# A change to a kernel

A Trainium2 kernel in Tile. Each change is traced through the code before it is run; then its result is given, and at the end why.

## The inputs

From the reference program:

~~~python
D_MODEL = 1024
BATCH = 1
SEQ = 512
DEPTH = 1
HEAD_DIM = 64
GDN_HEADS = 6
GDN_CONV = 4
GDN_CHUNK = 64
GDN_WIDTH = GDN_HEADS * HEAD_DIM
NSA_HEADS = 6
NSA_KV_HEADS = 2
NSA_GROUP = NSA_HEADS // NSA_KV_HEADS
NSA_WIDTH = NSA_HEADS * HEAD_DIM
NSA_KV_WIDTH = NSA_KV_HEADS * HEAD_DIM
CMP_LEN = 32
CMP_STRIDE = 16
CMP_HIDDEN = 256
SEL_BLOCK = 64
SEL_TOPK = 16
WINDOW = 512
Q_BLOCK = 128
FORCED_SCORE = 1e4
POOL_WINDOWS = (2, 4, 8, 16)
POOL_GROUP_DIM = 64
POOL_WIDTH = 4 * POOL_GROUP_DIM
D_MIX = GDN_WIDTH + NSA_WIDTH + POOL_WIDTH
IN_SPLITS = (3 * GDN_WIDTH, GDN_WIDTH, GDN_HEADS, GDN_HEADS, NSA_WIDTH, 6 * NSA_KV_WIDTH, 3 * NSA_HEADS, POOL_WIDTH)
D_IN = 3 * GDN_WIDTH + GDN_WIDTH + GDN_HEADS + GDN_HEADS + NSA_WIDTH + 6 * NSA_KV_WIDTH + 3 * NSA_HEADS + POOL_WIDTH
D_FF = 4 * D_MODEL
EPS = 1e-6
kernel_name = "hymba_gdn_nsa_pool_hybrid"
_drawn_inputs = setup_inputs
def setup_inputs(seed: int = 0) -> dict:
    key = jax.random.key(seed)
    keys = jax.random.split(key, 20)
    nrm = lambda k, shape, s: jax.random.normal(k, shape, jnp.float32) * s
    L = DEPTH
    x = nrm(keys[0], (BATCH, SEQ, D_MODEL), 1.0)
    norm_mix = 1.0 + nrm(keys[1], (L, D_MODEL), 0.02)
    w_in = nrm(keys[2], (L, D_MODEL, D_IN), D_MODEL ** -0.5)
    conv_w = nrm(keys[3], (L, GDN_CONV, 3 * GDN_WIDTH), GDN_CONV ** -0.5)
    a_log = jnp.log(jax.random.uniform(keys[4], (L, GDN_HEADS), jnp.float32, 1.0, 16.0))
    dt = jnp.exp(jax.random.uniform(keys[5], (L, GDN_HEADS), jnp.float32, math.log(1e-3), math.log(1e-1)))
    dt_bias = dt + jnp.log(-jnp.expm1(-dt))
    gdn_norm = 1.0 + nrm(keys[6], (L, HEAD_DIM), 0.02)
    nsa_q_norm = 1.0 + nrm(keys[7], (L, HEAD_DIM), 0.02)
    nsa_k_norm = 1.0 + nrm(keys[8], (L, 3, HEAD_DIM), 0.02)
    cmp_pos = nrm(keys[9], (L, 2, CMP_LEN, HEAD_DIM), 0.1)
    cmp_w1 = nrm(keys[10], (L, 2, CMP_LEN * HEAD_DIM, CMP_HIDDEN), (CMP_LEN * HEAD_DIM) ** -0.5)
    cmp_w2 = nrm(keys[11], (L, 2, CMP_HIDDEN, HEAD_DIM), CMP_HIDDEN ** -0.5)
    pool_w = nrm(keys[12], (L, len(POOL_WINDOWS), POOL_GROUP_DIM, POOL_GROUP_DIM), POOL_GROUP_DIM ** -0.5)
    pool_scale = 1.0 + nrm(keys[13], (L, POOL_WIDTH), 0.1)
    w_out = nrm(keys[14], (L, D_MIX, D_MODEL), (2 * DEPTH * D_MIX) ** -0.5)
    norm_ffn = 1.0 + nrm(keys[15], (L, D_MODEL), 0.02)
    w_ffn1 = nrm(keys[16], (L, D_MODEL, D_FF), D_MODEL ** -0.5)
    w_ffn2 = nrm(keys[17], (L, D_FF, D_MODEL), (2 * DEPTH * D_FF) ** -0.5)
    return {"x": x, "norm_mix": norm_mix, "w_in": w_in, "conv_w": conv_w, "a_log": a_log, "dt_bias": dt_bias,
            "gdn_norm": gdn_norm, "nsa_q_norm": nsa_q_norm, "nsa_k_norm": nsa_k_norm, "cmp_pos": cmp_pos,
            "cmp_w1": cmp_w1, "cmp_w2": cmp_w2, "pool_w": pool_w, "pool_scale": pool_scale, "w_out": w_out,
            "norm_ffn": norm_ffn, "w_ffn1": w_ffn1, "w_ffn2": w_ffn2}
def setup_inputs(seed=0):
    import zlib
    import numpy as np
    out = dict(_drawn_inputs(seed))
    spreads = {}
    factors = {'norm_mix': 4.423,
     'gdn_norm': 8.0,
     'nsa_q_norm': 8.0,
     'nsa_k_norm': 8.0,
     'cmp_pos': 11.716,
     'norm_ffn': 12.618,
     'pool_scale': 3.847}
    for name, (base, spread) in spreads.items():
        noise = np.random.default_rng([zlib.crc32(name.encode()), seed]).standard_normal(out[name].shape)
        drawn = base * np.exp(spread * noise) if base else spread * noise
        out[name] = __import__('jax').numpy.asarray(drawn.astype(out[name].dtype))
    for name, factor in factors.items():
        out[name] = (out[name] * factor).astype(out[name].dtype)
    return out
~~~

## The kernel

This version passes the check below. Parts that the changes do not touch are left out, as marked.

~~~python
from contextlib import ExitStack
import concourse.bass as bass
import concourse.tile as tile
from concourse import mybir
from concourse.bass import ts
from concourse.masks import make_identity
from concourse._compat import with_exitstack
F32 = mybir.dt.float32
F32R = mybir.dt.float32r
BF16 = mybir.dt.bfloat16
F16 = mybir.dt.float16
U16 = mybir.dt.uint16
I32 = mybir.dt.int32
AF = mybir.ActivationFunctionType
ALU = mybir.AluOpType
AX = mybir.AxisListType
PSUM = bass.MemoryType.PSUM
P = 128
T = 512
D = 1024
NT = T // P
KC = D // P
DFF = 4096
H = 6
HD = 64
NEG = -1e30
EPS = 1e-6
def f32v(ap):
    return ap.bitcast(F32)
@with_exitstack
def trunk_kernel(ctx, tc, x, norm_mix, w_in, conv_w, a_log, dt_bias, gdn_norm, nsa_q_norm, nsa_k_norm,
                 cmp_pos, cmp_w1, cmp_w2, pool_w, pool_scale, w_out, norm_ffn, w_ffn1, w_ffn2, out, dbg=None):
    nc = tc.nc
    V, S, G, PE, SY = nc.vector, nc.scalar, nc.gpsimd, nc.tensor, nc.sync
    def pool(name, bufs, side="left", space=None, reuse="tile"):
        kw = {} if space is None else {"space": space}
        return tc.tile_pool(name=name, bufs=bufs, side=side, reuse_waits=reuse, **kw)
    cst = ctx.enter_context(pool("cst", 1))
    sml = ctx.enter_context(pool("sml", 2))
    bank = ctx.enter_context(pool("bank", 1, space=PSUM))
    _n = [0]
    def nm(s):
        _n[0] += 1
        return f"{s}{_n[0]}"
    def banks(*ids):
        c = [0]
        def get():
            b_ = ids[c[0] % len(ids)]
            c[0] += 1
            return bank.tile([P, 512], F32, tag=f"b{b_}", name=nm("ps"))
        return get
    pm, pg, pa, pn = banks(0, 1, 2, 3), banks(4, 5, 6), banks(6), banks(7)
    def ctile(shape, dt, name):
        return cst.tile(shape, dt, tag=name, name=name)
# ... lines 55 to 61 left out
    xt = [xin.tile([P, D], F32, tag=f"x{i}", name=f"x{i}") for i in range(NT)]
    gmix = xin.tile([P, D], F32, tag="gmix", name="gmix")
# ... lines 64 to 67 left out
    ident = ctile([P, P], F32, "ident")
# ... lines 69 to 71 left out
    def bc(ap, name, n):
        t = ctile([P, n], F32, name)
        S.dma_start(t, ap.partition_broadcast(P))
        return t
    def rsqrt(y, a, n, p=P):
        V.tensor_single_scalar(y.bitcast(I32), a.bitcast(I32), 1, ALU.logical_shift_right)
        V.tensor_scalar(y.bitcast(I32), y.bitcast(I32), -1.0, float(0x5F3759DF), ALU.mult, ALU.add)
        V.tensor_scalar(a, a, -0.5, None, ALU.mult)
        t = sml.tile([P, n], F32, tag=f"rs{n}", name=nm("rs"))[:p]
        for _ in range(3):
            V.tensor_tensor(t, y, y, ALU.mult)
            V.tensor_tensor(t, t, a, ALU.mult)
            V.scalar_tensor_tensor(y, t, 1.5, y, ALU.add, ALU.mult)
    def load_half(parts, eng=None, pl_=None, tag=""):
        n = sum(v.shape[-1] for _, v in parts)
        pl_ = pl_ or wsp
        r = pl_.tile([P, 4, n], F32, tag="raw" + tag, name=nm("raw"))
        hi = pl_.tile([P, 4, n], F32R, tag="hi" + tag, name=nm("hi"))
        lo = pl_.tile([P, 4, n], F32R, tag="lo" + tag, name=nm("lo"))
        for c0, v in parts:
            SY.dma_start(r[:, :, c0:c0 + v.shape[-1]], v.rearrange("(k p) n -> p k n", p=P))
        S.copy(hi, r)
        (eng or V).tensor_tensor(lo, r, f32v(hi), ALU.subtract)
        return hi, lo
    def mm3(ps, ah, al, bh, bl, start, stop):
        PE.matmul(ps, ah, bh, start=start, stop=False)
        PE.matmul(ps, ah, bl, start=False, stop=False)
        PE.matmul(ps, al, bh, start=False, stop=stop)
    def split_rows(dst_h, dst_l, ps):
        S.copy(dst_h, ps)
        V.tensor_tensor(dst_l, ps, f32v(dst_h), ALU.subtract)
    def norm_transpose(src, gain, hh, hl, i, scr):
        ss = sml.tile([P, 1], F32, tag="ss1", name=nm("ss"))
        S.activation(scr, src, AF.Square, accum_out=ss)
        V.tensor_scalar(ss, ss, 1.0 / D, EPS, ALU.mult, ALU.add)
        r = sml.tile([P, 1], F32, tag="r1", name=nm("r"))
        rsqrt(r, ss, 1)
        V.scalar_tensor_tensor(scr, src, r, gain, ALU.mult, ALU.mult)
        for q in range(KC // 4):
            ps = pg()
            for k in range(4):
                PE.transpose(ps[:, ts(k, P)], scr[:, ts(4 * q + k, P)], ident)
            p3 = ps.rearrange("p (k t) -> p k t", k=4)
            split_rows(hh[:, 4 * q:4 * q + 4, ts(i, P)], hl[:, 4 * q:4 * q + 4, ts(i, P)], p3)
    hTh = hTp.tile([P, KC, T], F32R, tag="hTh", name="hTh")
    hTl = hTp.tile([P, KC, T], F32R, tag="hTl", name="hTl")
    win = w_in[0]
    slab_a = ([], [])
    for q in range(2):
        rows = slice(512 * q, 512 * q + 512)
        hl = load_half([(0, win[rows, 1536:1804]), (268, win[rows, 2700:2718])], G, xin, f"a{q}")
        for k in range(4):
            for c in range(2):
                slab_a[c].append(hl[c][:, k])
    for i in range(NT):
        scr = xin.tile([P, D], F32, tag="scr", name=nm("scr"), bufs=2)
# ... lines 128 to 133 left out
    ps = pn()
    PE.transpose(ps[:, :70], vrow, ident[:70, :70])
    vT = ctile([P, 70], F32, "vT")
    V.tensor_copy(vT, ps[:, :70])
# ... lines 138 to 144 left out
    gk_b = ctile([P, 3, HD], F32, "gk_b")
    V.tensor_tensor(gk_b, kn_b.rearrange("p (a d) -> p a d", a=3), qn_b.unsqueeze(1).to_broadcast([P, 3, HD]),
                    ALU.mult)
    gnh = ctile([P, HD], F32, "gnh")
    V.tensor_scalar(gnh, gn_b, 0.5, None, ALU.mult)
    def block_mask(name, cond_pattern):
        t = ctile([P, P], F32, name)
        G.memset(t, 1.0)
        step, base, mult = cond_pattern
        G.affine_select(t, t, [[step, P]], ALU.is_ge, 0.0, base=base, channel_multiplier=mult)
        G.memset(t[0:64, 64:128], 0.0)
        G.memset(t[64:128, 0:64], 0.0)
        return t
    sgt = block_mask("sgt", (-1, -1, 1))
    sle = block_mask("sle", (1, 0, -1))
    id2 = ctile([P, 64], F32, "id2")
    le64 = ctile([P, 64], F32, "le64")
    lvf = xin.tile([P, 6, 64], F32, tag="lvf", name="lvf")
    lv = ctile([P, 6, 64], U16, "lv")
    id16 = ctile([P, 64], F16, "id16")
    for p in range(2):
        h = slice(64 * p, 64 * p + 64)
        V.tensor_copy(id2[h], ident[h, h])
        G.tensor_copy(le64[h], sle[h, h])
    for m in range(6):
        n = 1 << m
        G.memset(lvf[:, m], 0.0)
        for p in range(2):
            h = slice(64 * p, 64 * p + 64)
            v = lvf[h, m].rearrange("p (b t) -> p b t", t=2 * n)[:, :, 0:n]
            G.memset(v, 1.0)
            G.affine_select(v, v, [[-2 * n, 32 // n], [0, n]], ALU.is_ge, 0.0, base=-n, channel_multiplier=1)
            G.affine_select(v, v, [[2 * n, 32 // n], [0, n]], ALU.is_ge, 0.0, base=2 * n - 1, channel_multiplier=-1)
    V.tensor_copy(lv, lvf)
    V.tensor_copy(id16, id2)
    blk1 = ctile([P, P], F32, "blk1")
    G.memset(blk1, 0.0)
    for p in range(2):
        G.memset(blk1[64 * p:64 * p + 64, 64 * p:64 * p + 64], 1.0)
    negf = xin.tile([P, P], F32, tag="negf", name="negf")
    G.memset(negf, 0.0)
    G.affine_select(negf, negf, [[-1, P]], ALU.is_ge, NEG, base=0, channel_multiplier=1)
    lt64 = ctile([P, 64], F32, "lt64")
    nm64 = ctile([P, 64], BF16, "nm64")
    V.tensor_tensor(lt64, le64, id2, ALU.subtract)
    V.tensor_scalar(nm64, le64, -NEG, NEG, ALU.mult, ALU.add)
    negb = ctile([P, P], BF16, "negb")
    G.tensor_copy(negb, negf)
    ngc = xin.tile([P, NT, 32], F32, tag="ngc", name="ngc")
    G.memset(ngc, 0.0)
    G.affine_select(ngc, ngc, [[P, NT], [-16, 32]], ALU.is_ge, NEG, base=-31, channel_multiplier=1)
# ... lines 196 to 200 left out
    G.affine_select(vld, vld, [[0, 1]], ALU.is_ge, 0.0, base=-31, channel_multiplier=1)
    rcp = ctile([P, 16], F32, "rcp")
    G.iota(rcp, [[1, 16]], base=1, channel_multiplier=0, allow_small_or_imprecise_dtypes=True)
    V.reciprocal(rcp, rcp)
    yTh, yTl = [None] * KC, [None] * KC
    def y_tiles(p_, cs):
        for c in cs:
            yTh[c] = p_.tile([P, T], F32R, tag=f"yTh{c}", name=f"yTh{c}")
            yTl[c] = p_.tile([P, T], F32R, tag=f"yTl{c}", name=f"yTl{c}")
# ... lines 210 to 212 left out
    gdp = gd.enter_context(pool("gd", 1))
    halves = [slice(0, 64), slice(64, 128)]
    BA = ctile([P, NT, 12], F32, "BA")
    gate = ctile([P, NT, 18], F32, "gate")
    XT = nsp.tile([P, 14, T], F32R, tag="XT", name="XT")
    Vt = nsp.tile([P, NT, 4, HD], F32, tag="Vt", name="Vt")
    VC = nsp.tile([96, 2, HD], F32, tag="VC", name="VC")
    KCT = nsp.tile([P, 2, 64], F32R, tag="KCT", name="KCT")
    kr = gdp.tile([P, NT, H, HD], F32, tag="kr", name="kr")
    qr = gdp.tile([P, NT, H, HD], F32, tag="qr", name="qr")
    vb = gdp.tile([P, NT, H, HD], F32, tag="vb", name="vb")
    zt = gdp.tile([P, NT, H, HD], F32, tag="zt", name="zt")
    def heads(ap, n):
        return ap.rearrange("p (h d) -> p h d", h=n)
    for i in range(NT):
        ps = pm()
        for k in range(KC):
            mm3(ps[:, :286], hTh[:, k, ts(i, P)], hTl[:, k, ts(i, P)], slab_a[0][k], slab_a[1][k],
                k == 0, k == KC - 1)
        S.copy(BA[:, i, :], ps[:, 0:12])
        S.copy(zt[:, i, 0:4], heads(ps[:, 12:268], 4))
        S.activation(gate[:, i, :], ps[:, 268:286], AF.Tanh, scale=0.5)
    V.tensor_scalar(gate, gate, 0.5, 0.5, ALU.mult, ALU.add)
    xes.close()
    tmp = rgt0.enter_context(pool("tmp", 2, side="right"))
    cse = ExitStack()
    cmp_ = cse.enter_context(pool("cmp", 1, side="right"))
    def chunks(parts):
        for q in range(2):
            hi, lo = load_half([(c0, v[512 * q:512 * q + 512]) for c0, v in parts])
            for k in range(4):
                yield 4 * q + k, hi[:, k], lo[:, k]
    def proj_tok(parts):
        pss = [pm() for _ in range(2)]
        for k, wh, wl in chunks(parts):
            for i in range(NT):
                d = pss[i // 2][:, 256 * (i % 2):256 * (i % 2) + 256]
                for n_, (a_, w_) in enumerate(((hTh, wh), (hTh, wl), (hTl, wh))):
                    PE.matmul(d, a_[:, k, ts(i, P)], w_, start=(k == 0 and n_ == 0 and i % 2 == 0),
                              stop=(k == KC - 1 and n_ == 2 and i % 2 == 1), skip_group_check=True)
        return [ps.rearrange("p (i n) -> p i n", i=2) for ps in pss]
    def proj_feat(cols):
        pss = [pm() for _ in cols]
        for k, wh, wl in chunks([(P * f, win[:, c:c + P]) for f, c in enumerate(cols)]
                                if len(cols) == 1 or cols[1] != cols[0] + P else [(0, win[:, cols[0]:cols[0] + 2 * P])]):
            for f, ps in enumerate(pss):
                mm3(ps, wh[:, ts(f, P)], wl[:, ts(f, P)], hTh[:, k, :], hTl[:, k, :], k == 0, k == KC - 1)
        return pss
    Fs = {}
    for a, ps in enumerate(proj_feat((1932, 2060))):
        for kv in range(2):
            F = cmp_.tile([P, 528], F32, tag="F", bufs=4, name=f"F{a}{kv}")
            G.memset(F[:, 504:528], 0.0)
            src = ps[64 * kv:64 * kv + 64]
            S.copy(F[0:64, 0:512], src)
            S.copy(F[64:128, 0:511], src[:, 1:512])
            Fs[a, kv] = F
    sp = ctile([P, NT, 12], F32, "sp")
    sp_e = ctile([P, NT, 12], F32, "sp_e")
    sp_u = ctile([P, NT, 12], F32, "sp_u")
    V.tensor_scalar(BA[:, :, 0:6], BA[:, :, 0:6], -1.0, None, ALU.mult)
    V.tensor_tensor(BA[:, :, 6:12], BA[:, :, 6:12], dt_b.unsqueeze(1).to_broadcast([P, NT, H]), ALU.add)
    V.scalar_tensor_tensor(sp_e, BA, -1.0, BA, ALU.mult, ALU.min)
    S.activation(sp_e, sp_e, AF.Exp)
    V.tensor_scalar(sp_u, sp_e, 1.0, None, ALU.add)
    S.activation(sp, sp_u, AF.Ln)
    V.tensor_scalar(sp_u, sp_u, -1.0, None, ALU.add)
    V.tensor_tensor(sp_e, sp_e, sp_u, ALU.subtract)
    V.tensor_tensor(sp, sp, sp_e, ALU.add)
    V.scalar_tensor_tensor(sp, BA, 0.0, sp, ALU.max, ALU.add)
    sbt = ctile([P, NT, H], F32, "sbt")
    S.activation(sbt, sp[:, :, 0:6], AF.Exp, scale=-0.5)
    ea = ctile([P, H], F32, "ea")
    S.activation(ea, al_b, AF.Exp)
    g = ctile([P, NT, H], F32, "g")
    V.scalar_tensor_tensor(g, sp[:, :, 6:12], -1.0, ea.unsqueeze(1).to_broadcast([P, NT, H]), ALU.mult, ALU.mult)
    g2 = g.rearrange("p i h -> p (i h)")
    gsc = pg()
    for n_, m_ in enumerate((sle, sgt, blk1)):
        PE.matmul(gsc[:, 24 * n_:24 * n_ + 24], m_, g2, start=True, stop=True)
    egc = ctile([P, 3, NT, H], F32, "egc")
    S.activation(egc.rearrange("p a i h -> p (a i h)"), gsc[:, 0:72], AF.Exp)
    ssk = ctile([P, NT, H], F32, "ssk")
    ssq = ctile([P, NT, H], F32, "ssq")
    def conv(kind, j, ps):
        t0 = {"q": 0, "k": 3, "v": 6}[kind] + j
        acc = tmp.tile([P, T], F32, tag="acc", name=nm("acc"))
        S.activation(acc, ps, AF.Copy, scale=cwT[:, 27 + t0:28 + t0])
        for sh in range(1, 4):
            c = 9 * (3 - sh) + t0
            V.scalar_tensor_tensor(acc[:, sh:], ps[:, :T - sh], cwT[:, c:c + 1], acc[:, sh:], ALU.mult, ALU.add)
        th = tmp.tile([P, T], F32, tag="th", name=nm("th"))
        S.activation(th, acc, AF.Tanh)
        V.scalar_tensor_tensor(acc, th, 1.0, acc, ALU.add, ALU.mult)
        tp = pg()
        for i in range(NT):
            PE.transpose(tp[:, ts(i, P)], acc[:, ts(i, P)], ident)
        t4 = tp.rearrange("p (i h d) -> p i h d", i=NT, h=2)
        hs = slice(2 * j, 2 * j + 2)
        if kind == "v":
            V.tensor_tensor(vb[:, :, hs, :], t4, sbt[:, :, hs].unsqueeze(3).to_broadcast([P, NT, 2, HD]), ALU.mult)
            return
        dst, ss = (kr, ssk) if kind == "k" else (qr, ssq)
        S.copy(dst[:, :, hs, :], t4)
        S.activation(th, tp, AF.Square)
        V.tensor_reduce(ss[:, :, hs], th.rearrange("p (i h d) -> p i h d", i=NT, h=2), AX.X, ALU.add)
    def unit_norm(kind):
        ss, dst = (ssk, kr) if kind == "k" else (ssq, qr)
        V.tensor_scalar(ss, ss, EPS, None, ALU.add)
        rs = ctile([P, NT, H], F32, f"rs{kind}")
        rsqrt(rs.rearrange("p i h -> p (i h)"), ss.rearrange("p i h -> p (i h)"), 24)
        if kind == "k":
            V.tensor_tensor(rs, rs, sbt, ALU.mult)
        else:
            V.tensor_scalar(rs, rs, 0.125, None, ALU.mult)
        for i in range(NT):
            G.tensor_tensor(dst[:, i], dst[:, i], rs[:, i].unsqueeze(2).to_broadcast([P, H, HD]), ALU.mult)
    def prep_heads(src, kg, qn, dst):
        n = len(dst)
        X = [tmp.tile([P, 2, 4, P], F32, tag="X", name=nm("X")) for _ in range(2)]
        for b in range(2):
            scr = tmp.tile([P, 2, 4, HD], F32, tag="th", name=nm("qks"))
            s_ = scr[:, :, 0:n]
            ss = sml.tile([P, 2, n], F32, tag=f"ssp{n}", name=nm("ss"))
            r = sml.tile([P, 2, n], F32, tag=f"rp{n}", name=nm("r"))
            S.activation(s_, src[b], AF.Square)
            V.tensor_reduce(ss, s_, AX.X, ALU.add)
            V.tensor_scalar(ss, ss, 1.0 / HD, EPS, ALU.mult, ALU.add)
            rsqrt(r.rearrange("p i h -> p (i h)"), ss.rearrange("p i h -> p (i h)"), 2 * n)
            if qn:
                V.tensor_scalar(r[:, :, 0:qn], r[:, :, 0:qn], 0.125, None, ALU.mult)
            V.tensor_tensor(s_, src[b], r.unsqueeze(3).to_broadcast([P, 2, n, HD]), ALU.mult)
            if qn < n:
                for i in range(2):
                    G.tensor_tensor(s_[:, i, qn:n], s_[:, i, qn:n],
                                    gk_b[:, kg].unsqueeze(1).to_broadcast([P, n - qn, HD]), ALU.mult)
            S.copy(X[b][:, :, 0:n, 0:HD].bitcast(F32R), s_)
            G.tensor_tensor(X[b][:, :, 0:n, HD:P], s_, X[b][:, :, 0:n, 0:HD], ALU.subtract)
        for h, x0 in enumerate(dst):
            ps = pn()
            for i in range(NT):
                PE.transpose(ps[:, ts(i, P)], X[i // 2][:, i % 2, h, :], ident)
            if h < qn:
                S.copy(XT[:, x0], ps)
            else:
                for c in range(2):
                    S.copy(XT[halves[c], x0 + c], ps[halves[c]])
                    V.tensor_copy(XT[halves[1 - c], x0 + c], ps[halves[c]])
    def flatten(a):
        f = cmp_.tile([P, 16, P], F32R, tag="fs", name=f"fs{a}")
        for kv in range(2):
            fp = cmp_.tile([P, 16, 32], F32, tag="fp", name=nm("fp"), bufs=2)
# ... lines 365 to 375 left out
    def compress_half(a, q):
# ... lines 377 to 388 left out
        w2 = cmp_.tile([P, 2, HD], F32, tag="w2", name=nm("w2"))
        S.dma_start(w2, cmp_w2[0, a].rearrange("(m p) d -> p m d", p=P))
        hid = cmp_.tile([P, 256], F32, tag="hid", name=nm("hid"))
# ... lines 392 to 395 left out
        hh = cmp_.tile([P, 128], F32, tag="hh", name=nm("hh"))
        ht = cmp_.tile([P, 128], F32, tag="ht", name=nm("ht"))
# ... lines 398 to 400 left out
        if a == 0:
# ... lines 402 to 404 left out
            kcs = cmp_.tile([64, HD], F32, tag="kcs", name=nm("kcs"))
            ss = sml.tile([P, 1], F32, tag="ss1", name=nm("ss"))
            r = sml.tile([P, 1], F32, tag="r1", name=nm("r"))
# ... lines 408 to 411 left out
            kx = cmp_.tile([64, 2, P], F32, tag="kx", name=nm("kx"))
# ... lines 413 to 420 left out
        else:
            vp = pn()
            for rep in range(3):
                for kv in range(2):
                    for m in range(2):
                        PE.matmul(vp[32 * rep:32 * rep + 32, ts(kv, HD)], hh[:, 64 * m + 32 * kv:64 * m + 32 * kv + 32],
                                  w2[:, m, :], start=(m == 0), stop=(m == 1))
            S.copy(VC, vp[0:96, 0:128].rearrange("p (k d) -> p k d", k=2))
    PW = ctile([P, 2, P], F32, "PW")
    G.memset(PW, 0.0)
    for f in range(2):
        for a in range(2):
            S.dma_start(PW[halves[a], f, halves[a]], pool_w[0, 2 * f + a])
    def pooling(f, ps):
        A = cmp_.tile([P, 528], F32, tag="F", bufs=4, name=nm("pA"))
        M = tmp.tile([P, T], F32, tag="acc", name=nm("pM"))
        G.memset(A[:, 0:16], 0.0)
        S.copy(A[:, 16:528], ps)
        cur, lo, sums = A, 0, {}
        for w in ((2, 4) if f == 0 else (2, 4, 8, 16)):
            nx = cmp_.tile([P, 528], F32, tag="F", bufs=4, name=nm("pw"))
            d = w // 2
            lo += d
            G.tensor_tensor(nx[:, lo:528], cur[:, lo:528], cur[:, lo - d:528 - d], ALU.add)
            sums[w] = cur = nx
        for a in range(2):
            w = (2, 4, 8, 16)[2 * f + a]
            h = halves[a]
            s, u = sums[w][h, 16:528], A[h, 16:528]
            V.scalar_tensor_tensor(M[h], s, 1.0 / w, u, ALU.mult, ALU.subtract)
            V.tensor_tensor(M[h, 0:w - 1], s[:, 0:w - 1], rcp[h, 0:w - 1], ALU.mult)
            V.tensor_tensor(M[h, 0:w - 1], M[h, 0:w - 1], u[:, 0:w - 1], ALU.subtract)
        pp = pn()
        PE.matmul(pp, PW[:, f, :], M, start=True, stop=True)
        sc = vT[:, 36 + f:37 + f]
        S.activation(yTh[6 + f], pp, AF.Copy, scale=sc)
        V.scalar_tensor_tensor(yTl[6 + f], pp, sc, f32v(yTh[6 + f]), ALU.mult, ALU.subtract)
    def gate_z(c0, ps, src):
        for b in range(2):
            n = src[b].shape[-1]
            t = tmp.tile([P, 2, 256], F32, tag="th", name=nm("zs"))[:, :, :n]
            S.activation(t, src[b], AF.Tanh, scale=0.5)
            zo = zt[:, 2 * b:2 * b + 2].rearrange("p i h d -> p i (h d)")[:, :, c0:c0 + n]
            V.scalar_tensor_tensor(zo, t, 1.0, src[b], ALU.add, ALU.mult)
            for i in range(2 * b, 2 * b + 2):
                z3 = zt[:, i, c0 // HD:(c0 + n) // HD, :]
                G.tensor_tensor(z3, z3, gnh.unsqueeze(1).to_broadcast([P, n // HD, HD]), ALU.mult)
    def vcopy(b0, pss):
        for b in range(2):
            S.copy(Vt[:, 2 * b:2 * b + 2, b0:b0 + 2, :],
                   pss[b][:, :, 0:128].rearrange("p i (k d) -> p i k d", k=2))
    def conv_slab(cols):
        fs = {"q": 0, "k": 384, "v": 768, "u": 2718}
        for (kind, j), ps in zip(cols, proj_feat([fs[k] + P * j for k, j in cols])):
            if kind == "u":
                pooling(j, ps)
            else:
                conv(kind, j, ps)
                if kind != "v" and j == 2:
                    unit_norm(kind)
    conv_slab((("k", 0), ("k", 1)))
    prep_heads([zt[:, 2 * b:2 * b + 2, 0:4] for b in range(2)], None, 4, (0, 1, 2, 3))
    compress_half(0, 0)
    conv_slab((("k", 2), ("q", 0)))
    compress_half(0, 1)
    conv_slab((("q", 1), ("q", 2)))
    compress_half(1, 0)
    conv_slab((("v", 0), ("v", 1)))
    compress_half(1, 1)
    conv_slab((("v", 2), ("u", 0)))
    conv_slab((("u", 1),))
    cse.close()
    gse = ExitStack()
    gs = gse.enter_context(pool("gs", 1))
    gw_ = [gs]
    St = gs.tile([P, H, HD], F32, tag="S", name="S")
    V.memset(St[0:64], 0.0)
    def bch(r):
        return r.unsqueeze(2).to_broadcast([P, H, HD])
    def bs(m):
        return m.unsqueeze(1).to_broadcast([P, 6, 64])
    KEEP = ("qdT", "LQ", "L16")
    def w1t(shape, name, bufs=None, dt=F32):
        kw = {} if bufs is None else {"bufs": bufs}
        return (gs if name in KEEP else gw_[0]).tile(shape, dt, tag=name, name=nm(name), **kw)
    def hcol(s_):
        return 2 * (s_ % 3) + s_ // 3
    def v6(ps):
        return ps[:, 0:384].rearrange("p (s c) -> p s c", s=6)
    def gdn_prep(i):
        kf, qf = kr[:, i], qr[:, i]
        gU = w1t([P, 2, 3, 64], "gU", 1)
        gi = g[:, i].rearrange("p (j a) -> p a j", a=2)
        for hp in range(2):
            G.tensor_tensor(gU[:, hp], gi[:, hp].unsqueeze(2).to_broadcast([P, 3, 64]),
                            le64.unsqueeze(1).to_broadcast([P, 3, 64]), ALU.mult)
        de = pg()
        PE.matmul(de[:, 0:384], sgt, gU.rearrange("p a j c -> p (a j c)"), start=True, stop=False, skip_group_check=True)
        PE.matmul(de[:, 0:384], identb, bs(nm64), start=False, stop=True, skip_group_check=True)
        D2 = w1t([P, 6, 2, 64], "D2", 1)
        S.activation(D2[:, :, 1, :], v6(de), AF.Exp)
        G.tensor_tensor(D2[:, :, 0, :], D2[:, :, 1, :], bs(lt64), ALU.mult)
        kq = w1t([P, 3, 2, 2, 64], "kq", 2)
        for src, dst in ((kf, kq[:, :, :, 0, :]), (qf, kq[:, :, :, 1, :])):
            ps = pg()
            for j in range(3):
                PE.transpose(ps[:, ts(j, P)], src[:, 2 * j:2 * j + 2, :].rearrange("p a d -> p (a d)"), ident)
            S.copy(dst, ps[:, 0:384].rearrange("p (j a t) -> p j a t", j=3, a=2))
        qd = w1t([P, H, HD], "qd", 1)
        G.tensor_tensor(qd, qf, bch(egc[:, 0, i]), ALU.mult)
        qdT = w1t([P, 2, 3, 64], "qdT", 4)
        ps = pg()
        for j in range(3):
            PE.transpose(ps[:, ts(j, P)], qd[:, 2 * j:2 * j + 2, :].rearrange("p a d -> p (a d)"), ident)
        for p in range(2):
            for hp in range(2):
                S.copy(qdT[halves[p], hp], ps[halves[hp], 0:384].rearrange("d (j a c) -> d j a c", j=3, a=2)[:, :, p])
        LQ = w1t([P, 6, 2, 64], "LQ", 4)
        for hp in range(2):
            kk = pg()
            for j in range(3):
                for p in range(2):
                    PE.matmul(kk[halves[p], ts(j, P)], kq[halves[hp], j, p, 0, :],
                              kq[halves[hp], j, p].rearrange("d a c -> d (a c)"), start=True, stop=True)
            V.tensor_tensor(LQ[:, 3 * hp:3 * hp + 3].rearrange("p s a c -> p (s a c)"), kk[:, 0:384],
                            D2[:, 3 * hp:3 * hp + 3].rearrange("p s a c -> p (s a c)"), ALU.mult)
        G.tensor_tensor(qf, kf, bch(egc[:, 1, i]), ALU.mult)
        G.tensor_tensor(kf, kf, bch(egc[:, 0, i]), ALU.mult)
        L16 = w1t([P, 6, 64], "L16", 4, F16)
        V.tensor_scalar(L16, LQ[:, :, 0, :], -1.0, None, ALU.mult)
        return dict(qdT=qdT, LQ=LQ, L16=L16)
    def sysmm(lhsT, rhs):
        ps = pg()
        for s_ in range(6):
            for p in range(2):
                PE.matmul(ps[halves[p], ts(s_, 64)], lhsT(halves[p], s_), rhs(halves[p], s_), start=True, stop=True)
        return v6(ps)
    def at(t):
        return lambda h, s_: t[h, s_]
    def gdn_solve(grp):
        T16, TT16 = {}, {}
        for m in range(6):
            W = {}
            for i, d in grp.items():
                W[i] = w1t([P, 6, 64], f"W{i}", 2, F16)
                V.tensor_copy(W[i], bs(id16))
                yp = sysmm(at(d["L16"]), (lambda h, s_: id16[h]) if m == 0 else at(T16[i]))
                V.copy_predicated(W[i], bs(lv[:, m]), yp)
            for i, d in grp.items():
                if m == 0:
                    nt = W[i]
                else:
                    nt = w1t([P, 6, 64], "T16", 8, F16)
                    S.copy(nt, sysmm(at(TT16[i]), at(W[i])))
                tt = w1t([P, 6, 64], "TT16", 8, F16)
                S.copy(tt, sysmm(at(W[i]), (lambda h, s_: id16[h]) if m == 0 else at(TT16[i])))
                T16[i], TT16[i] = nt, tt
        X, TT1, R = {}, {}, {}
        def residual(i):
            IX = w1t([P, 6, 64], "IX", 2)
            G.tensor_tensor(IX, bs(id2), X[i], ALU.subtract)
            R[i] = w1t([P, 6, 64], "R", 2, F16)
            LT = grp[i]["LQ"]
            V.tensor_tensor(R[i], IX, sysmm(lambda h, s_: LT[h, s_, 0], at(X[i])), ALU.subtract)
        for ab in ((0, 1), (2, 3)):
            for i in ab:
                X[i] = w1t([P, 6, 64], "X", 4)
                G.tensor_copy(X[i], T16[i])
            for i in ab:
                residual(i)
            for i in ab:
                x1 = w1t([P, 6, 64], "X", 4)
                V.tensor_tensor(x1, sysmm(at(TT16[i]), at(R[i])), X[i], ALU.add)
                X[i] = x1
                TT1[i] = w1t([P, 6, 64], "TT1", 2)
                V.tensor_tensor(TT1[i], sysmm(at(R[i]), at(TT16[i])), TT16[i], ALU.add)
                t16 = w1t([P, 6, 64], "TT16", 8, F16)
                S.copy(t16, TT1[i])
                TT16[i] = t16
            for i in ab:
                residual(i)
            for i in ab:
                TT = grp[i]["LQ"][:, :, 0, :]
                V.tensor_tensor(TT, sysmm(at(R[i]), at(TT16[i])), TT1[i], ALU.add)
                grp[i]["TT"] = TT
            for i in ab:
                ke, TT = kr[:, i], grp[i]["TT"]
                S.mul(ke, sysmm(lambda h, s_: ke[h, hcol(s_)], at(TT)), -1.0)
    def gdn_scan(i, d):
        o = w1t([P, 6, HD], "o")
        for p in range(2):
            h, nh = halves[p], halves[1 - p]
            wb, ob, kb = pg(), pg(), pg()
            for s_ in range(6):
                PE.matmul(wb[h, ts(s_, HD)], d["TT"][h, s_], vb[h, i, hcol(s_)], start=(s_ == 0), stop=False,
                          skip_group_check=True)
            for s_ in range(6):
                PE.matmul(wb[h, ts(s_, HD)], kr[h, i, s_], St[h, hcol(s_)], start=False, stop=(s_ == 5),
                          skip_group_check=True)
            gls = w1t([P, H, HD], "gls", 1)
            G.tensor_tensor(gls[h], St[h], egc[h, 2, i].unsqueeze(2).to_broadcast([64, H, HD]), ALU.mult)
            for s_ in range(6):
                PE.matmul(ob[h, ts(hcol(s_), HD)], d["qdT"][h, s_ // 3, s_ % 3], St[h, hcol(s_)], start=(s_ == 0), stop=False,
                          skip_group_check=True)
            vn = w1t([P, 6, HD], "vn")
            V.tensor_copy(vn[h], v6(wb)[h])
            for s_ in range(6):
                PE.matmul(kb[nh, ts(hcol(s_), HD)], qr[h, i, hcol(s_)], vn[h, s_], start=True, stop=True)
            V.tensor_tensor(St[nh], v6(kb)[nh], gls[h], ALU.add)
            for s_ in range(6):
                PE.matmul(ob[h, ts(hcol(s_), HD)], d["LQ"][h, s_, 1], vn[h, s_], start=False, stop=(s_ == 5),
                          skip_group_check=True)
            S.copy(o[h], v6(ob)[h])
        sq = w1t([P, H, HD], "sq", 1)
        ss = sml.tile([P, H], F32, tag="ss6", name=nm("ss"))
        r = sml.tile([P, H], F32, tag="r6", name=nm("r"))
        S.activation(sq, o, AF.Square)
        V.tensor_reduce(ss, sq, AX.X, ALU.add)
        V.tensor_scalar(ss, ss, 1.0 / HD, EPS, ALU.mult, ALU.add)
        rsqrt(r, ss, 6)
        V.tensor_tensor(o, o, bch(r), ALU.mult)
        G.tensor_tensor(o, o, zt[:, i], ALU.mult)
        ps = pg()
        for j in range(3):
            PE.transpose(ps[:, ts(j, P)], o[:, 2 * j:2 * j + 2].rearrange("p a d -> p (a d)"), ident)
        for j in range(3):
            split_rows(yTh[j][:, ts(i, P)], yTl[j][:, ts(i, P)], ps[:, ts(j, P)])
    with pool("gprep", 1) as gw_[0]:
        grp = {i: gdn_prep(i) for i in range(NT)}
    with pool("gsolve", 2) as gw_[0]:
        gdn_solve(grp)
    ps = proj_tok([(0, win[:, 1804:1932]), (128, win[:, 2188:2316])])
    prep_heads([p_.rearrange("p i (h d) -> p i h d", h=4) for p_ in ps], 1, 2, (4, 5, 6, 8))
    ps = proj_tok([(0, win[:, 2316:2572])])
    vcopy(0, ps)
    prep_heads([p_[:, :, 128:256].rearrange("p i (h d) -> p i h d", h=2) for p_ in ps], 2, 0, (10, 12))
    ps = proj_tok([(0, win[:, 2572:2700]), (128, win[:, 1152:1280])])
    vcopy(2, ps)
    gate_z(0, ps, [p_[:, :, 128:256] for p_ in ps])
    ps = proj_tok([(0, win[:, 1280:1536])])
# ... lines 661 to 664 left out
    for i in range(NT):
        gdn_scan(i, grp[i])
    pn, pt_, pa = banks(0, 1), banks(2, 3), banks(7)
    nwe = ExitStack()
    nw = nwe.enter_context(pool("nw", 2, side="right"))
    def cmp_probs(kv):
        sc = pn()
        PE.matmul(sc[:, 0:384], identb, ngcb3, start=True, stop=False, skip_group_check=True)
        for gg in range(3):
            for i in range(NT):
                c = slice(P * gg + 32 * i, P * gg + 32 * i + 32)
                for b in range(2):
                    PE.matmul(sc[:, c], XT[:, 3 * kv + gg, ts(i, P)], KCT[:, b, 32 * kv:32 * kv + 32], start=False,
                              stop=(gg == 2 and i == 3 and b == 1), skip_group_check=True)
        s3 = sc[:, 0:384].rearrange("p (s n) -> p s n", n=32)
        mx = sml.tile([P, 12], F32, tag="mx12", name=nm("mx"))
        sm = sml.tile([P, 12], F32, tag="sm12", name=nm("sm"))
        pc = nw.tile([P, NT, 3, 32], F32, tag="pc", bufs=1, name=nm("pc"))
        V.tensor_reduce(mx, s3, AX.X, ALU.max)
        pv = pc.rearrange("p i g n -> p g i n")
        for gg in range(3):
            V.tensor_tensor(pv[:, gg], s3[:, 4 * gg:4 * gg + 4], mx[:, 4 * gg:4 * gg + 4].unsqueeze(2).to_broadcast([P, 4, 32]),
                            ALU.subtract)
        S.activation(pc, pc, AF.Exp)
        V.tensor_reduce(sm, pc.rearrange("p i g n -> p (i g) n"), AX.X, ALU.add)
        V.reciprocal(sm, sm)
        s2 = sm.rearrange("p (i g) -> p i g", g=3)
        V.tensor_tensor(s2, s2, gate.rearrange("p i (h c) -> p i h c", c=3)[:, :, 3 * kv:3 * kv + 3, 0], ALU.mult)
        V.tensor_tensor(sm[:, 0:3], sm[:, 0:3], vld.to_broadcast([P, 3]), ALU.mult)
        V.tensor_tensor(pc.rearrange("p i g n -> p (i g) n"), pc.rearrange("p i g n -> p (i g) n"),
                        sm.unsqueeze(2).to_broadcast([P, 12, 32]), ALU.mult)
        tp = pt_()
        for i in range(NT):
            PE.transpose(tp[0:96, ts(i, P)], pc[:, i].rearrange("p g n -> p (g n)"), ident)
        pt = nw.tile([96, T], F32, tag=f"pcT{kv}", bufs=1, name=nm("pcT"))
        S.copy(pt, tp[0:96])
        return pt
    BLKS = ([(0, i) for i in range(4)], [(1, i) for i in range(1, 4)] + [(3, 3)], [(2, 2), (2, 3)])
    def probs(h, br):
        kv = h // 3
        kb = 6 + 4 * br + 2 * kv
        sm = sml.tile([P, NT], F32, tag="sm4", bufs=4, name=nm("sm"))
        Ps = []
        for i in range(NT):
            n = (i + 1) * P
            sc = pn()
            PE.matmul(sc[:, 0:n], XT[:, h, ts(i, P)], XT[:, kb, 0:n], start=True, stop=False)
            PE.matmul(sc[:, 0:n], XT[:, h, ts(i, P)], XT[:, kb + 1, 0:n], start=False, stop=False)
            PE.matmul(sc[:, n - P:n], identb, negb, start=False, stop=True)
            mx = sml.tile([P, 1], F32, tag="mx", bufs=4, name=nm("mx"))
            V.tensor_reduce(mx, sc[:, 0:n], AX.X, ALU.max, negate=True)
            p_ = nw.tile([P, n], F32, tag=f"P{i}", name=nm("P"))
            S.activation(p_, sc[:, 0:n], AF.Exp, bias=mx, accum_out=sm[:, i:i + 1])
# ... lines 718 to 726 left out
    def prob_T(Ps, b, eng):
        blks = BLKS[b]
        n = len(blks) * P
        tp = pt_()
        for c, (k, i) in enumerate(blks):
            PE.transpose(tp[:, ts(c, P)], Ps[i][:, ts(k, P)], ident)
        pt = nw.tile([P, n], F32, tag=f"pt{b}", name=nm("pt"))
        if eng:
            V.tensor_copy(pt, tp[:, :n])
        else:
            S.copy(pt, tp[:, :n])
        return pt
# ... lines 739 to 759 left out
    pm, pg = banks(4, 5), banks(6)
# ... lines 761 to 773 left out
    h2h = xp.tile([P, KC, T], F32R, tag="h2h", name="h2h")
    h2l = xp.tile([P, KC, T], F32R, tag="h2l", name="h2l")
    x2 = [xp.tile([P, D], F32, tag=f"x2{i}", name=f"x2{i}") for i in range(NT)]
    gffn = op.tile([P, D], F32, tag="gffn", name="gffn")
    def load_w(pl_, view, name):
        sh = [P, view.shape[1], view.shape[2]]
        r = wr.tile(sh, F32, tag="wr", name=nm(name))
        SY.dma_start(r, view)
        hi = pl_.tile(sh, F32R, tag="wh", name=nm(name))
        lo = pl_.tile(sh, F32R, tag="wl", name=nm(name))
        S.copy(hi, r)
        V.tensor_tensor(lo, r, f32v(hi), ALU.subtract)
        return hi, lo
    wo = {}
    def load_wo(q):
        wo[q] = load_w(wq, w_out[0, 256 * q:256 * q + 256, :].rearrange("(c p) n -> p c n", p=P), "wo")
# ... lines 790 to 794 left out
    for pas, cl in enumerate(((6, 7, 0, 1, 2), (3, 4, 5))):
        if pas:
            load_wo(2)
        for i in range(NT):
# ... lines 799 to 806 left out
            if pas:
                scr = op.tile([P, D], F32, tag="scr2", name=nm("scr"))
# ... lines 809 to 816 left out
    NE = 8
    FE = DFF // NE // P
    pm, pf = banks(4, 5), banks(0, 1, 2, 3, 6, 7)
    for e in range(NE):
        gts = []
        for q in range(FE // 2):
            f0 = e * FE + 2 * q
            wh, wl = load_w(wq, w_ffn1[0, :, f0 * P:f0 * P + 256].rearrange("(k p) n -> p k n", p=P), "w1")
            for f in range(2):
# ... lines 826 to 828 left out
                r = xp.tile([P, T], F32, tag="relu", name=nm("relu"), bufs=2)
                S.activation(r, ps, AF.Relu)
                V.tensor_tensor(r, r, r, ALU.mult)
                gh = gp.tile([P, T], F32R, tag="gh", name=nm("gh"))
                gl_ = gp.tile([P, T], F32R, tag="gl", name=nm("gl"))
# ... lines 834 to 851 left out
_INS = ["x", "norm_mix", "w_in", "conv_w", "a_log", "dt_bias", "gdn_norm", "nsa_q_norm", "nsa_k_norm", "cmp_pos",
        "cmp_w1", "cmp_w2", "pool_w", "pool_scale", "w_out", "norm_ffn", "w_ffn1", "w_ffn2"]
_OUTS = [((1, 512, 1024), "float32")]
def kernel(**inputs):
# ... lines 856 to 862 left out
    for name in _INS:
        a = _np.ascontiguousarray(inputs[name])
        arrays[f"in_{name}_dram"] = a
        args.append(nc.dram_tensor(f"in_{name}_dram", a.shape, _mybir.dt.from_np(a.dtype), kind="ExternalInput").ap())
    for i, (shape, dtype) in enumerate(_OUTS):
        dt = _mybir.dt.from_np(_np.dtype(dtype))
        args.append(nc.dram_tensor(f"out_{i}_dram", shape, dt, kind="ExternalOutput").ap())
# ... lines 870 to 874 left out
~~~

## The check

Each version is built for the chip and then run in the instruction-level simulator with its race detector on. The run must end, and the outputs must be finite and agree with the reference within bounds. A version can fail by a data race, a semaphore race, a deadlock, NaN or inf, wrong values, a read of memory that it has not written, or a refusal by the build. The simulator fills memory that was never written with NaN and refuses most reads of bytes that still belong to an earlier tile. Tile gives a tile its slot at its first write; tiles of one tag take their slots in the order in which the code first writes them, while other ready work may be reordered; a deadlock over slots is found when the kernel is built.

## Change 1, to the kernel above

~~~diff
--- before.py
+++ after.py
@@ -177,10 +177,10 @@
             G.affine_select(v, v, [[2 * n, 32 // n], [0, n]], ALU.is_ge, 0.0, base=2 * n - 1, channel_multiplier=-1)
     V.tensor_copy(lv, lvf)
     V.tensor_copy(id16, id2)
-    blk1 = ctile([P, P], F32, "blk1")
-    G.memset(blk1, 0.0)
+    chk = ctile([P, 2, P], F32, "chk")
+    G.memset(chk, 0.0)
     for p in range(2):
-        G.memset(blk1[64 * p:64 * p + 64, 64 * p:64 * p + 64], 1.0)
+        G.memset(chk[64 * p:64 * p + 64, p], 1.0)
     negf = xin.tile([P, P], F32, tag="negf", name="negf")
     G.memset(negf, 0.0)
     G.affine_select(negf, negf, [[-1, P]], ALU.is_ge, NEG, base=0, channel_multiplier=1)
@@ -288,10 +288,15 @@
     V.scalar_tensor_tensor(g, sp[:, :, 6:12], -1.0, ea.unsqueeze(1).to_broadcast([P, NT, H]), ALU.mult, ALU.mult)
     g2 = g.rearrange("p i h -> p (i h)")
     gsc = pg()
-    for n_, m_ in enumerate((sle, sgt, blk1)):
-        PE.matmul(gsc[:, 24 * n_:24 * n_ + 24], m_, g2, start=True, stop=True)
-    egc = ctile([P, 3, NT, H], F32, "egc")
-    S.activation(egc.rearrange("p a i h -> p (a i h)"), gsc[:, 0:72], AF.Exp)
+    gf = g.rearrange("p i h -> p (i h)")
+    for n_, m_ in enumerate((sle, sgt, chk[:, 0], chk[:, 1])):
+        PE.matmul(gsc[:, 24 * n_:24 * n_ + 24], m_, gf, start=True, stop=True)
+    egc = ctile([P, 2, NT, H], F32, "egc")
+    S.activation(egc.rearrange("p a i h -> p (a i h)"), gsc[:, 0:48], AF.Exp)
+    egl = ctile([P, NT, 2, 3], F32, "egl")
+    for a in range(2):
+        S.activation(egl[halves[a]].rearrange("d i p j -> d p i j"),
+                     gsc[halves[a], 48:96].rearrange("d (p i j b) -> d p i j b", p=2, i=NT, b=2)[:, :, :, :, a], AF.Exp)
     ssk = ctile([P, NT, H], F32, "ssk")
     ssq = ctile([P, NT, H], F32, "ssq")
     def conv(kind, j, ps):
@@ -493,13 +498,13 @@
     gse = ExitStack()
     gs = gse.enter_context(pool("gs", 1))
     gw_ = [gs]
-    St = gs.tile([P, H, HD], F32, tag="S", name="S")
-    V.memset(St[0:64], 0.0)
+    St = [gs.tile([P, 3, HD], F32, tag="S", name="S", bufs=3)]
+    V.memset(St[0], 0.0)
     def bch(r):
         return r.unsqueeze(2).to_broadcast([P, H, HD])
     def bs(m):
         return m.unsqueeze(1).to_broadcast([P, 6, 64])
-    KEEP = ("qdT", "LQ", "L16")
+    KEEP = ("qd", "LQ", "L16")
     def w1t(shape, name, bufs=None, dt=F32):
         kw = {} if bufs is None else {"bufs": bufs}
         return (gs if name in KEEP else gw_[0]).tile(shape, dt, tag=name, name=nm(name), **kw)
@@ -526,15 +531,8 @@
             for j in range(3):
                 PE.transpose(ps[:, ts(j, P)], src[:, 2 * j:2 * j + 2, :].rearrange("p a d -> p (a d)"), ident)
             S.copy(dst, ps[:, 0:384].rearrange("p (j a t) -> p j a t", j=3, a=2))
-        qd = w1t([P, H, HD], "qd", 1)
+        qd = w1t([P, H, HD], "qd", 4)
         G.tensor_tensor(qd, qf, bch(egc[:, 0, i]), ALU.mult)
-        qdT = w1t([P, 2, 3, 64], "qdT", 4)
-        ps = pg()
-        for j in range(3):
-            PE.transpose(ps[:, ts(j, P)], qd[:, 2 * j:2 * j + 2, :].rearrange("p a d -> p (a d)"), ident)
-        for p in range(2):
-            for hp in range(2):
-                S.copy(qdT[halves[p], hp], ps[halves[hp], 0:384].rearrange("d (j a c) -> d j a c", j=3, a=2)[:, :, p])
         LQ = w1t([P, 6, 2, 64], "LQ", 4)
         for hp in range(2):
             kk = pg()
@@ -548,7 +546,7 @@
         G.tensor_tensor(kf, kf, bch(egc[:, 0, i]), ALU.mult)
         L16 = w1t([P, 6, 64], "L16", 4, F16)
         V.tensor_scalar(L16, LQ[:, :, 0, :], -1.0, None, ALU.mult)
-        return dict(qdT=qdT, LQ=LQ, L16=L16)
+        return dict(qd=qd, LQ=LQ, L16=L16)
     def sysmm(lhsT, rhs):
         ps = pg()
         for s_ in range(6):
@@ -604,33 +602,58 @@
                 V.tensor_tensor(TT, sysmm(at(R[i]), at(TT16[i])), TT1[i], ALU.add)
                 grp[i]["TT"] = TT
             for i in ab:
-                ke, TT = kr[:, i], grp[i]["TT"]
-                S.mul(ke, sysmm(lambda h, s_: ke[h, hcol(s_)], at(TT)), -1.0)
+                gdn_mid(i, grp[i])
+    def gdn_mid(i, d):
+        TT, LQ, u, nw, qd = d["TT"], d["LQ"], vb[:, i], kr[:, i], d["qd"]
+        V.tensor_copy(u, sysmm(at(TT), lambda h, s_: vb[h, i, hcol(s_)]))
+        S.mul(nw, sysmm(at(TT), lambda h, s_: kr[h, i, hcol(s_)]), -1.0)
+        d["o"] = [pg(), pg()]
+        for x_ in range(2):
+            for j in range(3):
+                for p in range(2):
+                    s_, h = 3 * (p ^ x_) + j, halves[p]
+                    PE.matmul(d["o"][x_][h, ts(j, HD)], LQ[h, s_, 1], u[h, s_], start=(j == 0), stop=False,
+                              skip_group_check=True)
+        ps = [pg(), pg()]
+        for x_ in range(2):
+            for j in range(3):
+                for p in range(2):
+                    s_, h = 3 * (p ^ x_) + j, halves[p]
+                    PE.matmul(ps[x_][halves[p ^ x_], ts(j, 64)], nw[h, s_], qr[h, i, hcol(s_)], start=True, stop=True)
+                for n_ in range(2):
+                    for p in range(2):
+                        s_, h = 3 * (p ^ x_) + j, halves[p]
+                        PE.matmul(ps[x_][halves[p ^ x_], ts(3 + j, 64)], (nw[h, s_], qd[h, hcol(s_)])[n_],
+                                  (LQ[h, s_, 1], id2[h])[n_], start=(n_ == 0), stop=(n_ == 1))
+            S.copy(LQ[:, 3 * x_:3 * x_ + 3].rearrange("p s a c -> p a s c"),
+                   ps[x_][:, 0:384].rearrange("p (a s c) -> p a s c", a=2, s=3))
     def gdn_scan(i, d):
-        o = w1t([P, 6, HD], "o")
+        o = w1t([P, 3, 2, HD], "o")
+        u, LQ, ob = vb[:, i], d["LQ"], d["o"]
         for p in range(2):
-            h, nh = halves[p], halves[1 - p]
-            wb, ob, kb = pg(), pg(), pg()
-            for s_ in range(6):
-                PE.matmul(wb[h, ts(s_, HD)], d["TT"][h, s_], vb[h, i, hcol(s_)], start=(s_ == 0), stop=False,
-                          skip_group_check=True)
-            for s_ in range(6):
-                PE.matmul(wb[h, ts(s_, HD)], kr[h, i, s_], St[h, hcol(s_)], start=False, stop=(s_ == 5),
-                          skip_group_check=True)
-            gls = w1t([P, H, HD], "gls", 1)
-            G.tensor_tensor(gls[h], St[h], egc[h, 2, i].unsqueeze(2).to_broadcast([64, H, HD]), ALU.mult)
-            for s_ in range(6):
-                PE.matmul(ob[h, ts(hcol(s_), HD)], d["qdT"][h, s_ // 3, s_ % 3], St[h, hcol(s_)], start=(s_ == 0), stop=False,
-                          skip_group_check=True)
-            vn = w1t([P, 6, HD], "vn")
-            V.tensor_copy(vn[h], v6(wb)[h])
-            for s_ in range(6):
-                PE.matmul(kb[nh, ts(hcol(s_), HD)], qr[h, i, hcol(s_)], vn[h, s_], start=True, stop=True)
-            V.tensor_tensor(St[nh], v6(kb)[nh], gls[h], ALU.add)
-            for s_ in range(6):
-                PE.matmul(ob[h, ts(hcol(s_), HD)], d["LQ"][h, s_, 1], vn[h, s_], start=False, stop=(s_ == 5),
-                          skip_group_check=True)
-            S.copy(o[h], v6(ob)[h])
+            if i + p < NT:
+                kb = pg()
+                for j in range(3):
+                    for a in range(2):
+                        PE.matmul(kb[halves[a], ts(j, HD)], qr[halves[p], i, 2 * j + a], u[halves[p], 3 * a + j],
+                                  start=(j == 0), stop=False, skip_group_check=True)
+                gls = w1t([P, 3, HD], "gls", 1)
+                G.tensor_tensor(gls, St[-1], egl[:, i, p].unsqueeze(2).to_broadcast([P, 3, HD]), ALU.mult)
+                for j in range(3):
+                    for a in range(2):
+                        PE.matmul(kb[halves[a], ts(j, HD)], LQ[halves[a], 3 * (a ^ p) + j, 0], St[-1][halves[a], j],
+                                  start=False, stop=(j == 2), skip_group_check=True)
+                St.append(gs.tile([P, 3, HD], F32, tag="S", name=nm("S"), bufs=3))
+                V.tensor_tensor(St[-1], kb[:, 0:192].rearrange("p (j d) -> p j d", j=3), gls, ALU.add)
+        for x_ in range(2):
+            for j in range(3):
+                for p in range(2):
+                    a = p ^ x_
+                    PE.matmul(ob[x_][halves[p], ts(j, HD)], LQ[halves[a], 3 * x_ + j, 1], St[2 * i + p][halves[a], j],
+                              start=False, stop=(j == 2), skip_group_check=True)
+            for p in range(2):
+                S.copy(o[halves[p], :, p ^ x_], ob[x_][halves[p], 0:192].rearrange("p (j d) -> p j d", j=3))
+        o = o.rearrange("p j a d -> p (j a) d")
         sq = w1t([P, H, HD], "sq", 1)
         ss = sml.tile([P, H], F32, tag="ss6", name=nm("ss"))
         r = sml.tile([P, H], F32, tag="r6", name=nm("r"))
~~~

### Trace

1. The diff, hunk by hunk.
 - `blk1` becomes `chk` [P,2,P], one column block of ones per partition half.
 - `gsc` gets four 24-column products instead of three. `egc` shrinks to two planes, and `egl` [P,4,2,3] is new.
 - `St` becomes a list of [P,3,64] tiles, tag "S", bufs 3. KEEP holds "qd" in place of "qdT".
 - `gdn_prep` drops the `qdT` transposes and keeps `qd` with 4 slots.
 - `gdn_solve` calls the new `gdn_mid`. It overwrites `vb[:, i]` and `kr[:, i]`, opens `d["o"] = [pg(), pg()]`, takes two more `pg()` tiles and rewrites `LQ`.
 - `gdn_scan` is rewritten over `kb`, `gls`, the `St` list and `d["o"]`.

2. The constants. `G.memset(chk[64 * p:64 * p + 64, p], 1.0)` writes [64,128] after the zero fill, so both planes are written before `chk[:, 0]` and `chk[:, 1]` are read as [128,128] stationary operands. The products land in columns 0:24, 24:48, 48:72 and 72:96 of one bank, each started and stopped, with nothing accumulating later. Every column of `gsc[:, 0:96]` is written.

3. `egl`. Is the regrouping right? Columns 48:96 split as p=2, i=4, j=3, b=2, giving 48. Head index 2j+b matches the layout of `g`. For a=0, partitions 0:64 take even heads; for a=1, partitions 64:128 take odd heads. The output view d,i,p,j permuted to d,p,i,j has shape [64,2,4,3], equal to the input. `egl[:, i, p]` is [P,3], then broadcast to [P,3,64]. All of it is written before use, and shapes agree.

4. Removed `egc` plane 2 and `qdT`. The remaining readers of `egc` use planes 0 and 1 only: `qd`, `qf` and `kf` in `gdn_prep`. `qdT` had its readers in the old scan, and that code is gone. No reader is orphaned.

5. Space. `qd` with 4 slots of 1536 bytes replaces `qdT` with 4 slots of 1536 bytes. "S" goes from 1536 to 3 × 768 = 2304 bytes, `chk` adds 512 bytes, and `egl` is 96 bytes where a 96-byte plane of `egc` goes. "gls" halves and "vn" goes. Growth is small, so no sum is needed.

6. The state list. Scan i reads `St[2*i]` and `St[2*i+1]`, and creates up to `St[2*i+2]`. With 3 slots, does a new tile wait on something later? At i=1, p=0, `St[3]` takes the slot of `St[0]`, last read by scan 0's `ob` matmuls, which precede it. At i=1, p=1, `St[4]` takes the slot of `St[1]`, also last read in scan 0. At i=3, p=1, `i + p < NT` is false and nothing is made; the last index read is `St[7]`, which was made at i=3, p=0. The slots suffice.

7. Operand legality in `gdn_mid`. `LQ[h, s_, 1]` and `u[h, s_]` are [64,64] blocks at partition 0 or 64, both on the same half. `ps[x_]` uses columns 0:384. Group 3+j is started on one half by `n_ == 0`, and its `n_ == 1` matmul follows before any other start on that half, since the other p writes the other two quadrants. So no clearing of bits falls between the pair. The copy into `LQ` regroups [P,2,3,64] on both sides. `nw` is local here, so the later outer `nw` pool is not involved.

8. The PSUM tiles. The printed `banks(4, 5, 6)` supplies `pg`, and `bank` is `pool("bank", 1, space=PSUM)`: one slot per tag, hence one live tile per bank. A `pg()` call takes the next of three tags. Within one `gdn_mid` call, after the two `sysmm` tiles, the four calls are o[0], o[1], ps[0], ps[1]. Starting the count at c: tags c, c+1, c+2, c+3 mod 3. So ps[1] always has the tag of o[0]. With c on tag b4: o[0]=b4, o[1]=b5, ps[0]=b6, ps[1]=b4.

9. Is o[0] released before ps[1] is first written? o[0] is first written in `gdn_mid` by `PE.matmul(d["o"][x_][h, ts(j, HD)], LQ[h, s_, 1], u[h, s_], start=(j == 0), stop=False, ...)`. It is kept in `d["o"]`, and its last uses are in `gdn_scan`: the matmuls into `ob[x_]` and `S.copy(o[halves[p], :, p ^ x_], ob[x_][halves[p], 0:192]...)`. A tile's slot goes back only after all its accessors, and those include the scan's. Both tiles share b4, and first writes follow code order, so o[0] comes first. ps[1] therefore waits for scan 0's copy.

10. Does scan 0's copy need ps[1]? For i=0, x_=0, p=1, the `ob[0]` matmul has a=1 and reads `St[1][halves[1], j]`. `St[1]` is written from `kb`, whose p=0, a=1 matmuls read `LQ[halves[1], 3 * (a ^ p) + j, 0]`, that is entries 3 to 5. Those entries are to be rewritten by the x_=1 `S.copy` out of ps[1]. So: ps[1] waits for the release of o[0], that waits for the copy in scan 0, that for `St[1]`, that for `LQ[:, 3:6]`, that for ps[1]. It is a true dependency circle, and reordering other ready work cannot break it.

11. Could an unprinted line change `pg`? Four chunks each hold two `o` tiles until their scans, and every scan comes after all of `gdn_solve`. That is eight live one-bank tiles, and PSUM has eight banks per partition, as the Trainium skill states. `ps`, the `sysmm` tiles, and then `proj_tok` and `prep_heads` need banks in the same stretch. No assignment of `pg` would satisfy that. The scan's `kb = pg()` would also meet held tags.

12. Weighing. The constants, `egl`, the `St` rotation and the operand shapes close. The circle over the slot of o[0] is met in the first `gdn_mid` call, i=0, on every schedule. It is a slot deadlock, which the build would find before any value is computed. No shape or space refusal shows earlier. The forecast is deadlock.

Verdict before the run: it deadlocks (chance of passing: 3 in 100).

### Result

The version deadlocked.

~~~text
DeadlockException: Deadlock detected!
Tile ps406_2896 (needed by I-2916, InstMatmult from kernel.py::622) is waiting for a slot of tag 'b5' of pool 'bank' (bufs=1); all of that tag's slots are held by ps403_2881.
Tile ps407_2935 (needed by I-2936, InstMatmult from kernel.py::554) is waiting for a slot of tag 'b6' of pool 'bank' (bufs=1); all of that tag's slots are held by ps404_2882.
Tile ps420_3041 (needed by I-3042, InstMatmult from kernel.py::554) is waiting for a slot of tag 'b4' of pool 'bank' (bufs=1); all of that tag's slots are held by ps411_2977.
If the tiles on a line above must be live at the same time, raise bufs= for their tag or give some of them another tag.
  line 893, in kernel: with _tile.TileContext(nc, schedule_with_timeline_sim=True) as tc:
~~~

## Trying a fix

Steps 8 to 10 found it: ps406, `ps[1]`, waits on 'b5', held by ps403, `o[0]`; ps407 waits on ps404, `o[1]`. The partial output must leave PSUM inside `gdn_mid`. Also, the x_=0 copy overwrites `LQ[halves[1], 0:3, 1]` before x_=1 reads it; both copies must follow.

~~~diff
--- before.py
+++ after.py
@@ -608,11 +608,4 @@
         V.tensor_copy(u, sysmm(at(TT), lambda h, s_: vb[h, i, hcol(s_)]))
         S.mul(nw, sysmm(at(TT), lambda h, s_: kr[h, i, hcol(s_)]), -1.0)
-        d["o"] = [pg(), pg()]
-        for x_ in range(2):
-            for j in range(3):
-                for p in range(2):
-                    s_, h = 3 * (p ^ x_) + j, halves[p]
-                    PE.matmul(d["o"][x_][h, ts(j, HD)], LQ[h, s_, 1], u[h, s_], start=(j == 0), stop=False,
-                              skip_group_check=True)
         ps = [pg(), pg()]
         for x_ in range(2):
@@ -626,9 +619,11 @@
                         PE.matmul(ps[x_][halves[p ^ x_], ts(3 + j, 64)], (nw[h, s_], qd[h, hcol(s_)])[n_],
                                   (LQ[h, s_, 1], id2[h])[n_], start=(n_ == 0), stop=(n_ == 1))
+        S.copy(qd, sysmm(lambda h, s_: LQ[h, s_, 1], at(u)))
+        for x_ in range(2):
             S.copy(LQ[:, 3 * x_:3 * x_ + 3].rearrange("p s a c -> p a s c"),
                    ps[x_][:, 0:384].rearrange("p (a s c) -> p a s c", a=2, s=3))
     def gdn_scan(i, d):
         o = w1t([P, 3, 2, HD], "o")
-        u, LQ, ob = vb[:, i], d["LQ"], d["o"]
+        u, LQ, oi = vb[:, i], d["LQ"], d["qd"]
         for p in range(2):
             if i + p < NT:
@@ -647,11 +642,14 @@
                 V.tensor_tensor(St[-1], kb[:, 0:192].rearrange("p (j d) -> p j d", j=3), gls, ALU.add)
         for x_ in range(2):
+            ob = pg()
             for j in range(3):
                 for p in range(2):
                     a = p ^ x_
-                    PE.matmul(ob[x_][halves[p], ts(j, HD)], LQ[halves[a], 3 * x_ + j, 1], St[2 * i + p][halves[a], j],
-                              start=False, stop=(j == 2), skip_group_check=True)
+                    PE.matmul(ob[halves[p], ts(j, HD)], LQ[halves[a], 3 * x_ + j, 1], St[2 * i + p][halves[a], j],
+                              start=(j == 0), stop=(j == 2), skip_group_check=True)
             for p in range(2):
-                S.copy(o[halves[p], :, p ^ x_], ob[x_][halves[p], 0:192].rearrange("p (j d) -> p j d", j=3))
+                a = p ^ x_
+                V.tensor_tensor(o[halves[p], :, a], ob[halves[p], 0:192].rearrange("p (j d) -> p j d", j=3),
+                                oi[halves[p], 3 * a:3 * a + 3], ALU.add)
         o = o.rearrange("p j a d -> p (j a) d")
         sq = w1t([P, H, HD], "sq", 1)
~~~

At most three `pg` tiles are live in `gdn_mid`: `ps[0]`, `ps[1]` and the partial output. The last is copied into `qd` once the `ps` matmuls have read it, then both copies rewrite `LQ`. The scan adds `qd` to a fresh accumulation whose bits are cleared at j == 0. No SBUF is added. The remaining risks are the total space of the change, the left-out lines before the scan, and the interleaved groups in `ps`; the operand algebra recounts cleanly, so a pass is likely. Chance of passing: 82 in 100.

The patched version failed with a data race.

~~~text
PsumBankConflict: PSUM bank conflict (core 0): PE WRITE(ps510_3986) and the earlier PE WRITE(ps510_3986) both use PSUM bank 2, partitions 64-95, and nothing orders them: the earlier instruction is PE instruction #3385 and engine PE is only synchronized with PE instructions through #3283. PSUM collision: two Tensor Engine matmuls from different row tiles (stationary operands at SBUF partitions 0 and 64, tiling mode 64x64) write the same PSUM bank quadrant (partitions 64-127 and 64-127) without ordering. The PE array runs different row tiles of one tiling mode concurrently; on trn2 this is NRT error 1004 (PSUM_COLLISION) at 4 or more fp32 columns per matmul and silently wrong sums at 1-2 columns. Order the two with a semaphore wait, or put them on different banks. (neuron-cc's scheduler fences such pairs, in a pass concourse does not run; Tile serializes the accesses to each PSUM bank.)
[cut]
~~~

### A second try, on top of the first

The deadlock is gone, and a fault it hid shows. The message, cut at its end, names two matmuls into ps510, partitions 64-127, with stationary operands at 0 and 64. The tile is likely a scan's `kb`, the only printed tile of the change with such a pair. At p=0, a=1 the first group writes `kb[halves[1]]` from `qr[halves[0]]`, and the second adds from `LQ[halves[1]]`. At p=1, a=0 the rows are 64, then 0. The change's second loop set it off; queue order alone does not fence two row tiles. A repair must give each output half one row tile: the `qr` products keep `kb`, and the `LQ` products get their own tile. VectorE takes one PSUM input per instruction, so `kb` is first added into `gls`.

~~~diff
--- before.py
+++ after.py
@@ -632,13 +632,15 @@
                     for a in range(2):
                         PE.matmul(kb[halves[a], ts(j, HD)], qr[halves[p], i, 2 * j + a], u[halves[p], 3 * a + j],
-                                  start=(j == 0), stop=False, skip_group_check=True)
+                                  start=True, stop=True)
                 gls = w1t([P, 3, HD], "gls", 1)
                 G.tensor_tensor(gls, St[-1], egl[:, i, p].unsqueeze(2).to_broadcast([P, 3, HD]), ALU.mult)
+                V.tensor_tensor(gls, kb[:, 0:192].rearrange("p (j d) -> p j d", j=3), gls, ALU.add)
+                kl = pg()
                 for j in range(3):
                     for a in range(2):
-                        PE.matmul(kb[halves[a], ts(j, HD)], LQ[halves[a], 3 * (a ^ p) + j, 0], St[-1][halves[a], j],
-                                  start=False, stop=(j == 2), skip_group_check=True)
+                        PE.matmul(kl[halves[a], ts(j, HD)], LQ[halves[a], 3 * (a ^ p) + j, 0], St[-1][halves[a], j],
+                                  start=True, stop=True)
                 St.append(gs.tile([P, 3, HD], F32, tag="S", name=nm("S"), bufs=3))
-                V.tensor_tensor(St[-1], kb[:, 0:192].rearrange("p (j d) -> p j d", j=3), gls, ALU.add)
+                V.tensor_tensor(St[-1], kl[:, 0:192].rearrange("p (j d) -> p j d", j=3), gls, ALU.add)
         for x_ in range(2):
             ob = pg()
~~~

In `kb` both output halves now come from row tile p, and in `kl` each half a comes from row tile a. `ps` and `ob` already have one row tile per output half. `kb` is read before `kl` is first written, so the added tile closes no circle over slots. The sum of the three terms is unchanged but for rounding order. What remains is a value or a left-out line not yet reached; the simulator had already run into the scan. Chance of passing: 88 in 100.

The patched version passed the check.

The run bears out the split of `kb` and `kl`; no run tested the moved `LQ` copies alone, nor the patched version on a chip. The patch cures the faults, giving up the accumulator kept open into the scan and the shared state bank. "the only printed tile of the change" is false: `d["o"][1]` had such a pair until the first try. "`kb` is read before `kl` is first written" is not assured: the two come from consecutive `pg()` calls, so they have different tags, and the matmuls into `kl` wait for no reader of `kb`. No circle arises, because the reader of `kb` needs nothing from `kl`. "A repair must give each output half one row tile" is too strict: a semaphore wait between the two matmuls would also do, as the message says.

## Why change 1 failed

For the deadlock the deciding rule is that with bufs=1, a tag's one slot stays held until the last use of the tile in it; the message names the held tags and their holders. Before the change each PSUM tile of the scan was opened and drained inside one `gdn_scan`, and each half of it was written by one row tile.

The second fault's rule: two matmuls from different row tiles of one tiling mode may not write one PSUM bank and quadrant without a wait or an explicit drain between them, as the Trainium skill's PSUM page states. Queue order, which is all that Tile gives two TensorE instructions that write one tile, is no such wait.

On a chip. The build stops while the instructions are being ordered, so no program exists and nothing reaches a chip.

The trace in hindsight. The forecast was right, by the right cause, and steps 8 to 10 decided it.

Step 9 is false in one value: "Both tiles share b4"; the message puts the pair on b5. Step 8 had only assumed b4 as a starting point, and the circle is the same.

Step 7 missed, in "The copy into `LQ` regroups [P,2,3,64] on both sides", that the x_=0 copy destroys entries 0 to 2 on half 1 before x_=1 reads them. The patched version moves the copies, but no run shows the wrong values.

No step compared the row tiles that meet in one output half. In `kb` on the output half with a != p, and in `d["o"][1]` once the scan adds to it, the two groups come from different halves of SBUF. The run of the first patched version reported such a pair.

Step 11's eight held tiles count correctly: four chunks times two. Steps 8 to 10 did not rest on left-out lines; the message confirms the three tags of `pg`. Steps 4 and 5 took it that the left-out lines hold no other reader of `egc` and leave enough space; the patched version, which passed, bears both out.

To carry over. When a change opens a PSUM accumulator in one phase and closes it in a later one, count the calls on its bank rotation until the tag comes round again, and check whether the closing phase needs what that later tile produces. Apart from that, in any PSUM tile look for matmuls that write one bank and quadrant from different row tiles of one tiling mode: they need a semaphore wait or an explicit drain between them, different banks or quadrants, or one row tile.
